# A change to a kernel

A Trainium2 kernel in Tile. Each change is traced through the code before it is run; then its result is given, and at the end why.

## The inputs

From the reference program:

~~~python
D_MODEL = 1024
BATCH = 1
SEQ = 512
DEPTH = 1
D_MIX = D_MODEL
N_MIXERS = 4
GROUP_W = D_MIX // N_MIXERS
HEAD_DIM = 64
N_HEADS_G = GROUP_W // HEAD_DIM
SSD_STATE = 128
SSD_CONV = 4
SSD_CHUNK = 128
RWKV_DECAY_LORA = 32
RWKV_A_LORA = 32
RWKV_GATE_LORA = 64
RWKV_GN_EPS = 64e-5
GLA_DK = GROUP_W // 2
GLA_HEAD_K = GLA_DK // N_HEADS_G
GLA_GATE_LORA = 16
GLA_GATE_TAU = 16.0
GLA_CHUNK = 64
MLSTM_CONV = 4
MLSTM_CHUNK = 64
N_EXPERTS = 32
TOP_K = 4
D_EXPERT = D_MODEL
SWIGLU_LIMIT = 7.0
SWIGLU_ALPHA = 1.702
EXPERT_BLOCK = 128
PLE_DIM = 256
DEEPNORM_ALPHA = (2 * DEPTH) ** 0.25
DEEPNORM_BETA = (8 * DEPTH) ** -0.25
LN_EPS = 1e-5
NORM_EPS = 1e-5
SSD_SPLITS = (GROUP_W, GROUP_W, SSD_STATE, SSD_STATE, N_HEADS_G)
RWKV_SPLITS = (GROUP_W, GROUP_W, GROUP_W, RWKV_DECAY_LORA, RWKV_A_LORA, RWKV_GATE_LORA)
GLA_SPLITS = (GLA_DK, GLA_DK, GROUP_W, GLA_GATE_LORA, GROUP_W)
MLSTM_SPLITS = (GROUP_W, GROUP_W, GROUP_W, N_HEADS_G, N_HEADS_G, GROUP_W)
~~~

The reference program's inputs, by name, type and shape:

~~~text
x: float32 [1, 512, 1024]
p: float32 [1, 1, 512, 256]
w_in: float32 [1, 1024, 3484]
w_out: float32 [1, 1024, 1024]
ln1_g: float32 [1, 1024]
ln1_b: float32 [1, 1024]
ssd_conv_w: float32 [1, 4, 512]
ssd_conv_b: float32 [1, 512]
ssd_a_log: float32 [1, 4]
ssd_dt_bias: float32 [1, 4]
ssd_d: float32 [1, 4]
ssd_norm_g: float32 [1, 256]
rwkv_mu: float32 [1, 896]
rwkv_w0: float32 [1, 256]
rwkv_w_up: float32 [1, 32, 256]
rwkv_a0: float32 [1, 256]
rwkv_a_up: float32 [1, 32, 256]
rwkv_g_up: float32 [1, 64, 256]
rwkv_k_k: float32 [1, 256]
rwkv_k_a: float32 [1, 256]
rwkv_r_k: float32 [1, 4, 64]
rwkv_ln_g: float32 [1, 256]
rwkv_ln_b: float32 [1, 256]
gla_gate_up: float32 [1, 16, 128]
gla_gate_b: float32 [1, 128]
gla_norm_g: float32 [1, 256]
mlstm_conv_w: float32 [1, 4, 512]
mlstm_conv_b: float32 [1, 512]
mlstm_i_b: float32 [1, 4]
mlstm_f_b: float32 [1, 4]
mlstm_norm_g: float32 [1, 256]
router_w: float32 [1, 1024, 32]
router_b: float32 [1, 32]
exp_w_gu: float32 [1, 32, 1024, 2048]
exp_b_gu: float32 [1, 32, 2048]
exp_w_down: float32 [1, 32, 1024, 1024]
exp_b_down: float32 [1, 32, 1024]
ple_gate_w: float32 [1, 1024, 1024]
ple_proj: float32 [1, 256, 1024]
ln2_g: float32 [1, 1024]
ln2_b: float32 [1, 1024]
~~~

## The kernel

This version passes the check below. Parts that the changes do not touch are left out, as marked.

~~~python
import math
from contextlib import ExitStack
import concourse.bass as bass
import concourse.tile as tile
from concourse import mybir
from concourse._compat import with_exitstack
F32 = mybir.dt.float32
F32R = mybir.dt.float32r
BF = mybir.dt.bfloat16
I32 = mybir.dt.int32
U32 = mybir.dt.uint32
AF = mybir.ActivationFunctionType
ALU = mybir.AluOpType
PSUM = bass.MemoryType.PSUM
DRAM = bass.MemoryType.DRAM
ALPHA = 2.0 ** 0.25
T = 512
D = 1024
E = 32
NT = 4
KT = 8
C0 = math.exp(-0.5)
SLOTS = {"rb": 14, "xh": 8, "wr": 2, "wh": 2, "wl": 2, "zb": 5, "zc": 7, "yy": 2, "rc": 4, "rd": 7, "mc": 6, "md": 4}
BANKS = {"r": 3, "o": 1, "p": 2, "m": 2}
RING2 = 9
BLOCKS = ["lora", "rk0", "rk1", "rr0", "rr1", "rv0", "rv1", "small", "sx0", "sx1", "sB", "sC",
          "mq0", "mq1", "mk0", "mk1", "gq", "gk"]
BI = {n: i for i, n in enumerate(BLOCKS)}
GROUPS = ["sz", "go", "mv", "gv", "mo"]
GI = {n: i for i, n in enumerate(GROUPS)}
PV = {}
def _pv(name, n):
    PV[name] = (sum(w for _, w in PV.values()), n)
for _n, _w in (("mu", 7), ("w0", 2), ("a0", 2), ("kk", 2), ("ka", 2), ("rk", 2), ("lng", 2), ("lnb", 2),
               ("scw", 16), ("scb", 4), ("ggb", 1), ("mcw", 16), ("mcb", 4)):
    _pv(_n, _w)
NPV = sum(w for _, w in PV.values())
@with_exitstack
def tile_hybrid_trunk(ctx: ExitStack, tc: tile.TileContext, A, out, dbg=None):
    nc = tc.nc
    v, s, g, pe, sy = nc.vector, nc.scalar, nc.gpsimd, nc.tensor, nc.sync
    const = ctx.enter_context(tc.tile_pool(name="const", bufs=1))
    dram = ctx.enter_context(tc.tile_pool(name="dram", bufs=1, space=DRAM))
    ident = const.tile([128, 128], F32, name="ident")
    g.memset(ident, 1.0)
    g.affine_select(out=ident, in_=ident, compare_op=ALU.is_equal, fill=0.0, base=0,
                    pattern=[[-1, 128]], channel_multiplier=1)
    ones = const.tile([128, 128], F32, name="ones")
    v.memset(ones, 1.0)
    tri = const.tile([128, 128], F32, name="tri")
    g.affine_select(out=tri, in_=ones, compare_op=ALU.is_ge, fill=0.0, base=0,
                    pattern=[[1, 128]], channel_multiplier=-1)
    x1d = dram.tile([T, D], F32, name="x1d")
    accd = dram.tile([T + 128, D], F32, name="accd")
    ovt = dram.tile([128, E + 2], F32, name="ovt")
    ove = dram.tile([128, 1], I32, name="ove")
    R = {
        "rankm": const.tile([128, NT, E], F32, name="rankm"),
        "aux": const.tile([128, NT, E, 6], BF, name="aux"),
        "cnt": const.tile([128, E], F32, name="cnt"),
        "biasd": dram.tile([96, 3 * D], BF, name="biasd"),
        "sel": const.tile([96, E], BF, name="sel"),
        "iota": const.tile([128, 128], BF, name="iota"),
        "trash": const.tile([128, 1], F32, name="trash"),
    }
    rbp = ctx.enter_context(tc.tile_pool(name="rbp", bufs=1))
    with ExitStack() as mix:
        mixers(tc, nc, A, rbp, dram, mix, ident, ones, tri, x1d, accd, R, dbg)
    if dbg is not None and "acc" not in dbg:
        return
    moe(ctx, tc, nc, A, ident, rbp, R, x1d, accd, ovt, ove, out, dbg)
def _rsqrt(nc, pool, y, x, scale, eps, name):
    v = nc.vector
    z, a = pool.tile(y.shape, F32, name=name + "z"), pool.tile(y.shape, F32, name=name + "a")
    yi = y.bitcast(I32)
    v.tensor_scalar(z, x, scale, eps, op0=ALU.mult, op1=ALU.add)
    v.tensor_scalar(yi, z.bitcast(I32), 1, None, op0=ALU.arith_shift_right)
    v.tensor_scalar(yi, yi, -1.0, 1597463007.0, op0=ALU.mult, op1=ALU.add)
    for _ in range(3):
        v.scalar_tensor_tensor(a, y, -0.5, y, op0=ALU.mult, op1=ALU.mult)
        v.tensor_mul(a, a, z)
        v.scalar_tensor_tensor(y, a, 1.5, y, op0=ALU.add, op1=ALU.mult)
def mixers(tc, nc, A, rbp, dram, mix, ident, ones, tri, x1d, accd, R, dbg):
    v, s, g, pe, sy = nc.vector, nc.scalar, nc.gpsimd, nc.tensor, nc.sync
    mp = mix.enter_context(tc.tile_pool(name="mp", bufs=1))
    wk = mix.enter_context(tc.tile_pool(name="wk", bufs=1))
    pg = mix.enter_context(tc.tile_pool(name="pg", bufs=1, space=PSUM))
    def tl(tag, shape, name, dtype=F32):
        return (rbp if tag == "rb" else wk).tile(shape, dtype, name=name, tag=tag, bufs=SLOTS[tag])
    def ps(tag, name):
        return pg.tile([128, 512], F32, name=name, tag=tag, bufs=BANKS[tag])
    def mm(o, l, r, start=True, stop=True, **kw):
        pe.matmul(o, l, r, start=start, stop=stop, **kw)
    def flat(t):
        return t.rearrange("p a b -> p (a b)")
    W2 = [128, 2, 512]
    def split(src, shape, name, hi="wh", lo="wl", raw="wr"):
        w = tl(raw, shape, name)
        sy.dma_start(w, src)
        wh, wl = tl(hi, shape, name + "h", F32R), tl(lo, shape, name + "l", F32R)
        s.activation(wh, w, AF.Copy)
        v.tensor_sub(wl, w, wh.bitcast(F32))
        return wh, wl
    def wsplit(i):
        return split(A["wA"][i], [128, KT, 128], "w")
    w0 = wsplit(0)
    x2 = [split(A["xT"][:, 2 * h:2 * h + 2], W2, f"x{h}", "xh", "xh", "zb") for h in range(4)]
    xh, xl = [x[0] for x in x2], [x[1] for x in x2]
    pv = mp.tile([128, NPV], F32, name="pv")
    tv = mp.tile([128, 16], F32, name="tv")
    up = mp.tile([128, 256], F32, name="up")
    gup = mp.tile([128, 128], F32, name="gup")
    gv = mp.tile([128, 4, 256], F32, name="gv")
# ... lines 114 to 117 left out
    def P(name, i=0, t=pv):
        o, n = PV[name]
        assert i < n
        return t[:, o + i:o + i + 1]
    omu = mp.tile([128, 7], F32, name="omu")
    v.tensor_scalar(omu, pv[:, 0:7], -1.0, 1.0, op0=ALU.mult, op1=ALU.add)
    pvh = mp.tile([128, NPV], F32, name="pvh")
    v.tensor_scalar(pvh, pv, 0.5, None, op0=ALU.mult)
    H = lambda name, i=0: P(name, i, pvh)
    kb = mp.tile([128, 2], F32, name="kb")
# ... lines 128 to 136 left out
    m64 = mp.tile([128, 2, 64], F32, name="m64")
# ... lines 138 to 143 left out
    mbd = mp.tile([128, 128], F32, name="mbd")
    g.tensor_copy(mbd, tri)
    g.memset(mbd[0:64, 64:128], 0.0)
    def proj(name):
        i = BI[name]
        wh, wl = w0 if i == 0 else wsplit(i)
        p = ps("p", "pj")
        n = 0
        for a, b in ((wh, xh), (wl, xh), (wh, xl)):
            for k in range(KT):
                mm(p, a[:, k], b[k // 2][:, k % 2], start=(n == 0), stop=(n == 3 * KT - 1))
                n += 1
        return p
    def projt(name):
        i = GI[name]
        w = [split(A["wT"][i, h], [128, 4, 256], "w") for h in range(2)]
        for c in range(NT):
            tk = slice(128 * c, 128 * c + 128)
            p = ps("p", "pt")
            n = 0
            for a, b in ((0, xh), (1, xh), (0, xl)):
                for k in range(KT):
                    mm(p[:, 0:256], b[k // 2][:, k % 2, tk], w[k // 4][a][:, k % 4], start=(n == 0), stop=(n == 3 * KT - 1))
                    n += 1
            yield p[:, 0:256]
    Y = {}
    def finish_tm(name, k, i, y, tag, pt="m"):
        if k // 2 not in Y:
            Y[k // 2] = (tl(tag, W2, name + "h", F32R), tl(tag, W2, name + "l", F32R))
# ... lines 173 to 180 left out
        if dbg is not None and name in dbg:
            sy.dma_start(dbg[name][128 * i:128 * i + 128], y)
    def rsqrt(y, x, scale, eps, name):
        _rsqrt(nc, mp, y, x, scale, eps, name)
    def shift_mix(p, i, dst):
        s.activation(dst, p, AF.Copy, scale=omu[:, i:i + 1])
        v.scalar_tensor_tensor(dst[:, 1:], p[:, :511], P("mu", i), dst[:, 1:], op0=ALU.mult, op1=ALU.add)
    HP = [(j, p, slice(64 * p, 64 * p + 64)) for j in range(2) for p in range(2)]
    def rwkv():
# ... lines 190 to 213 left out
        ep, em, eex = tl("rb", W2, "ep"), tl("rb", W2, "em"), sgw
        s.activation(ep, cs, AF.Exp, scale=-C0 / 2)
# ... lines 216 to 231 left out
        AR = [tl("rb", [128, 8, 2, 64], f"AR{j}") for j in range(2)]
        KB = [tl("rb", [128, 8, 2, 64], f"KB{j}") for j in range(2)]
# ... lines 234 to 238 left out
        pend = mp.tile([128, 2, 8, 1], F32, name="pend")
# ... lines 240 to 245 left out
            v.scalar_tensor_tensor(rr_[:, j], rr_[:, j], P("rk", j), kp[:, j], op0=ALU.mult, op1=ALU.mult)
        G = [tl("rb", [128, 2, 4, 2, 64], f"G{i}") for i in range(NT)]
        gd = dram.tile([2, NT, 2, 4, 32, 32], F32, name="gd")
# ... lines 249 to 288 left out
        td = [dram.tile([2, 2, 32, 512], F32, name=f"td{n}") for n in range(2)]
        for t_, src in zip(td, (Tx, Tn)):
            sy.dma_start(t_.rearrange("q d b n -> (q d b) n"), flat(src))
        AQ = tl("rb", [128, 32, 32], "AQ")
# ... lines 293 to 312 left out
        SS = mp.tile([128, 2, 2, 2, 64], F32, name="SS")
        g.memset(SS, 0.0)
        SP = mp.tile([128, 2, 64], F32, name="SP")
        def turned(c):
            tk = slice(64 * c, 64 * c + 64)
            KT_, VU = tl("rd", [128, 256], "KT"), tl("rd", [128, 4, 64], "VU")
            p_ = ps("o", "kT")
            for j in range(2):
                pe.transpose(p_[:, 128 * j:128 * j + 128], KB[j][:, c].rearrange("p a b -> p (a b)"), ident)
                pe.transpose(p_[0:64, 256 + 128 * j:384 + 128 * j], rv_[:, j, tk], ident)
            s.activation(KT_, p_[:, 0:256], AF.Copy)
            s.activation(VU[0:64].rearrange("p a b -> p (a b)"), p_[0:64, 256:512], AF.Copy)
            return KT_, VU
        ahead = turned(0)
        for c in range(8):
            i, cc = c // 2, c % 2
            S0, S1 = SS[:, c % 2], SS[:, (c + 1) % 2]
            KT_, VU = ahead
            if c < 7:
                ahead = turned(c + 1)
            W = tl("rd", [128, 4, 64], "W")
# ... lines 334 to 366 left out
            mu = mp.tile([128, 3, 4], F32, name=f"rmu{i}")
# ... lines 368 to 392 left out
    def conv(name, w, b, i, t=None):
        p = proj(name)
        t, th = t or tl("zc", [128, 512], "c_" + name), tl("rc" if t else "mc", [128, 512], "th")
        s.activation(t, p, AF.Identity, scale=H(w, 4 * i + 3), bias=H(b, i))
        for d in (1, 2, 3):
            v.scalar_tensor_tensor(t[:, d:], p[:, :512 - d], H(w, 4 * i + 3 - d), t[:, d:], op0=ALU.mult, op1=ALU.add)
        s.activation(th, t, AF.Tanh)
        v.scalar_tensor_tensor(t, th, 1.0, t, op0=ALU.add, op1=ALU.mult)
        return t
    Z = {}
    q8 = lambda n: mp.tile([128, NT, 8], F32, name=n)
    q4 = lambda n: mp.tile([128, NT, 4], F32, name=n)
    def bc4(ap):
        return ap[:, None].to_broadcast([128, NT, 4])
    def group(name, fn, tag="zb"):
        t_ = Z[name] = tl(tag, [128, NT, 256], "z_" + name)
        for i, p in enumerate(projt(name)):
            if fn == "value":
                s.activation(t_[:, i], p, AF.Copy)
            else:
                s.activation(t_[:, i], p, AF.Tanh, scale=0.5)
            if fn == "silu":
                v.scalar_tensor_tensor(t_[:, i], t_[:, i], 1.0, p, op0=ALU.add, op1=ALU.mult)
    def small():
# ... lines 417 to 447 left out
        s.activation(ge, p, AF.Abs, bias=P("ggb"))
        s.activation(ge, ge, AF.Exp, scale=-1.0)
        s.activation(ge, ge, AF.Ln, bias=kb[:, 1:2])
# ... lines 451 to 455 left out
        Z["la"], Z["ge"], Z["eq"] = la, ge, eq
    def wide(src, name, tag="mc"):
        t = tl(tag, [128, NT, 4, 32], name)
        g.memset(t, 0.0)
        v.tensor_copy(t[:, :, :, 0], src)
        return t.rearrange("p i h c -> p i (h c)")
    def rows_of(src, name, pt, tag):
        w = wide(src, name + "w", tag)
        p = ps(pt, name)
        for c in range(NT):
            pe.transpose(p[:, 128 * c:128 * c + 128], w[:, c], ident)
        return p
    def cols_of(rows, name, pt):
        p = ps(pt, name)
        for c in range(NT):
            pe.transpose(p[:, 128 * c:128 * c + 128], rows[:, 128 * c:128 * c + 128], ident)
        return p.rearrange("p (i h c) -> p i h c", i=NT, h=4)[:, :, :, 0]
    h64_ = lambda t: t.rearrange("p (h d) -> p h d", d=64)
    def ssd():
        sp = Z["sp"]
        xs, Bf, Cf = Z["xs"], Z["Bf"], Z["Cf"]
        sA, adt = mp.tile([128, 4], F32, name="sA"), q4("adt")
# ... lines 478 to 482 left out
        ac = mp.tile([128, 2, NT, 4], F32, name="ac")
# ... lines 484 to 496 left out
        prev = mp.tile([128, 2, 4, 64], F32, name="prev")
        for c in range(NT):
# ... lines 499 to 540 left out
            sq, sr = tl("md", [128, 256], "sq"), mp.tile([128, 2], F32, name=f"srs{c}")
# ... lines 542 to 545 left out
    def mlstm():
# ... lines 547 to 558 left out
        for i in reversed(range(NT)):
# ... lines 560 to 579 left out
            rd = mp.tile([128, 5, 4], F32, name=f"rd{i}")
# ... lines 581 to 597 left out
    def gla():
# ... lines 599 to 630 left out
        for c in range(NT):
# ... lines 632 to 652 left out
            gr = mp.tile([128, 2, 4], F32, name=f"grs{c}")
# ... lines 654 to 659 left out
    def biases():
        zr = tl("mc", [128, 512], "zr")
        g.memset(zr, 0.0)
        for h in range(2):
            sy.dma_start(accd[T:, 512 * h:512 * h + 512], zr)
        it = tl("md", [128, 128], "it", I32)
        g.iota(it, pattern=[[1, 128]], base=0, channel_multiplier=0)
        v.tensor_copy(R["iota"], it)
        g.iota(it[:, 0:1], pattern=[[1, 1]], base=T, channel_multiplier=1)
        v.tensor_copy(R["trash"], it[:, 0:1])
        for q in range(3):
            v.tensor_copy(R["sel"][32 * q:32 * q + 32], ident[32 * q:32 * q + 32, 32 * q:32 * q + 32])
        for c in range(6):
            cc = slice(512 * c, 512 * c + 512)
            b0, bb = tl("mc", [96, 512], "b0"), tl("md", [96, 512], "bb", BF)
            for q in range(3):
                sy.dma_start(b0[32 * q:32 * q + 32], A["bias"][:, cc])
            s.activation(bb, b0, AF.Copy)
            for n in (64, 32):
                g.tensor_sub(b0[0:n], b0[0:n], bb[0:n])
                s.activation(bb[0:n], b0[0:n], AF.Copy)
            sy.dma_start(R["biasd"][:, cc], bb)
    late = dbg is None or "x1" in dbg or "acc" in dbg
    xt, L = [], {}
    def residual():
        for n in ("ln1_g", "ln1_b"):
            L[n] = tl("zb", [128, D], n)
            sy.dma_start(L[n], A[n].to_broadcast([128, D]))
        L["rw"] = tl("mc", [128, KT, E], "rw")
        sy.dma_start(L["rw"], A["rw"])
        L["rb"] = mp.tile([128, E], F32, name="rb")
        sy.dma_start(L["rb"], A["rb"].to_broadcast([128, E]))
        for i in range(NT):
            xt.append(tl("xh", [128, D], f"xt{i}"))
            sy.dma_start(xt[i], A["xt"][:, i])
            s.activation(xt[i], xt[i], AF.Copy, scale=ALPHA)
    def mixed(i, h, kq, w):
        (wh, wl), (yh, yl) = w, Y[kq]
        tk = slice(128 * i, 128 * i + 128)
        p = ps("p", "mix")
        for kk in range(2):
            mm(p, yh[:, kk, tk], wh[:, kk], start=(kk == 0), stop=False)
            mm(p, yl[:, kk, tk], wh[:, kk], start=False, stop=False)
            mm(p, yh[:, kk, tk], wl[:, kk], start=False, stop=(kk == 1))
        hs = slice(512 * h, 512 * h + 512)
        v.tensor_add(xt[i][:, hs], xt[i][:, hs], p)
    def wout(h, kq, *tags):
        return split(A["wO"][h, kq], [128, 2, 512], "wo", *tags)
    def outproj(kq):
        for h in range(2):
            w = wout(h, kq)
            for i in reversed(range(NT)):
                mixed(i, h, kq, w)
    lgt = tl("md", [128, NT, E], "lgt")
    mx = mp.tile([128, NT, 8], F32, name="mx")
    mi = mp.tile([128, NT, 8], U32, name="mi")
    st = mp.tile([128, NT, 2, 6], F32, name="st")
    ag = mp.tile([128, NT, 2], F32, name="ag")
    rs = mp.tile([128, NT, 2], F32, name="rs")
    def norm1(i):
        for h in range(2):
            mixed(i, h, 3, w3[h])
            v.bn_stats(st[:, i, h], xt[i][:, 512 * h:512 * h + 512])
        v.bn_aggr(ag[:, i], st[:, i].rearrange("p a b -> p (a b)"))
        rsqrt(rs[:, i, 0:1], ag[:, i, 1:2], 1.0, 1e-5, f"ln{i}")
        for h in range(2):
            hs = slice(512 * h, 512 * h + 512)
            v.scalar_tensor_tensor(xt[i][:, hs], xt[i][:, hs], ag[:, i, 0:1], L["ln1_g"][:, hs],
                                   op0=ALU.subtract, op1=ALU.mult)
            v.scalar_tensor_tensor(xt[i][:, hs], xt[i][:, hs], rs[:, i, 0:1], L["ln1_b"][:, hs],
                                   op0=ALU.mult, op1=ALU.add)
    def router(i):
        xT = tl("zb", [128, KT, 128], "xT")
        for h in range(2):
            p = ps("m", "x1T")
            for k in range(4):
                pe.transpose(p[:, 128 * k:128 * k + 128], xt[i][:, 512 * h + 128 * k:512 * h + 128 * k + 128], ident)
            if h:
                v.tensor_copy(flat(xT[:, 4 * h:4 * h + 4]), p)
            else:
                s.activation(flat(xT[:, 4 * h:4 * h + 4]), p, AF.Copy)
        p = ps("m", "lg")
        for k in range(KT):
            mm(p[:, 0:E], xT[:, k], L["rw"][:, k], start=(k == 0), stop=(k == KT - 1))
        v.tensor_add(lgt[:, i], p[:, 0:E], L["rb"])
        v.max(mx[:, i], lgt[:, i])
        v.max_index(mi[:, i], mx[:, i], lgt[:, i])
        sy.dma_start(x1d[128 * i:128 * i + 128], xt[i])
        if dbg is not None and "acc" not in dbg:
            sy.dma_start(dbg["x1"][128 * i:128 * i + 128], xt[i])
        s.activation(xt[i], xt[i], AF.Copy, scale=ALPHA)
        sy.dma_start(accd[128 * i:128 * i + 128], xt[i])
    rwkv()
    v.tensor_scalar(gv[:, 1:4], gv[:, 1:4], 0.5, None, op0=ALU.mult)
# ... lines 754 to 758 left out
    ssd()
    if late:
        biases()
    group("go", "silu")
    for i in range(NT):
        g.tensor_mul(Z["go"][:, i], Z["go"][:, i], gv[:, 2])
    group("gv", "value")
    gla()
    for nm, i in (("mq", 0), ("mk", 2)):
        Z[nm] = tl("rb", W2, nm)
        for j in range(2):
            conv(f"{nm}{j}", "mcw", "mcb", i + j, Z[nm][:, j])
    Z["mv"] = tl("zb", [128, NT, 4, 65], "mv")
    g.memset(Z["mv"][:, :, :, 64:65], 1.0)
    for i, p in enumerate(projt("mv")):
        s.activation(Z["mv"][:, i, :, 0:64], h64_(p), AF.Copy)
    group("mo", "tanh", "rb")
    if late:
        residual()
        for kq in (0, 2, 1):
            outproj(kq)
        w3 = [wout(h, 3, "rb", "rb") for h in range(2)]
    mlstm()
    if not late:
        return
    for i in reversed(range(NT)):
        norm1(i)
        router(i)
    i32f = mp.tile([128, E], F32, name="i32f")
    v.tensor_copy(i32f, R["iota"][:, 0:E])
    mif = mp.tile([128, NT, 8], F32, name="mif")
    v.tensor_copy(mif, mi)
    gt = mp.tile([128, NT, 4], F32, name="gt")
    gs_ = mp.tile([128, NT, 1], F32, name="gsum")
# ... lines 793 to 805 left out
    mskb = mp.tile([128, NT, E], BF, name="mskb")
# ... lines 807 to 818 left out
    v.tensor_copy(R["cnt"], p[:, 128:128 + E])
    rk = R["rankm"]
    v.scalar_tensor_tensor(rk.rearrange("p a b -> p (a b)"), p[:, 0:NT * E], 1.0, msk.rearrange("p a b -> p (a b)"),
                           op0=ALU.add, op1=ALU.mult)
    v.tensor_scalar(rk, rk, -1.0, None, op0=ALU.add)
    v.tensor_tensor(oh, oh, gt[:, :, :, None].to_broadcast([128, NT, 4, E]), op=ALU.mult)
    gw = tl("rd", [128, NT, E], "gw")
    v.tensor_add(gw, oh[:, :, 0], oh[:, :, 1])
    v.tensor_add(gw, gw, oh[:, :, 2])
    v.tensor_add(gw, gw, oh[:, :, 3])
    aux = R["aux"]
    it2 = mp.tile([128, 1], I32, name="it2")
    g.iota(it2, pattern=[[1, 1]], base=0, channel_multiplier=1)
    for i in range(NT):
        g.memset(aux[:, i, :, 0], 128.0 * i)
    g.tensor_copy(aux[:, :, :, 1], it2[:, :, None].to_broadcast([128, NT, E]))
    g.memset(aux[:, :, :, 2], 1.0)
    for i in range(3):
        v.tensor_copy(aux[:, :, :, 3 + i], gw)
        if i < 2:
            v.tensor_sub(gw, gw, aux[:, :, :, 3 + i])
def moe(ctx, tc, nc, A, ident, rbp, R, x1d, accd, ovt, ove, out, dbg):
    v, s, g, pe, sy = nc.vector, nc.scalar, nc.gpsimd, nc.tensor, nc.sync
    hp = ctx.enter_context(tc.tile_pool(name="hp", bufs=3))
    ep = ctx.enter_context(tc.tile_pool(name="ep", bufs=1))
    ring2 = ctx.enter_context(tc.tile_pool(name="ring2", bufs=RING2))
    main = ExitStack()
    wp = main.enter_context(tc.tile_pool(name="wp", bufs=4))
    dp = main.enter_context(tc.tile_pool(name="dp", bufs=2))
    xp = main.enter_context(tc.tile_pool(name="xp", bufs=1))
    pp = ctx.enter_context(tc.tile_pool(name="pp", bufs=2, space=PSUM))
    pd = ctx.enter_context(tc.tile_pool(name="pd", bufs=1, space=PSUM))
    xg = [xp.tile([128, D], F32, name=f"xg{i}") for i in range(2)]
    for i in range(2):
        g.memset(xg[i], 0.0)
    ixg = ep.tile([128, E], I32, name="ixg")
    ixs = ep.tile([128, E], I32, name="ixs")
    gate = ep.tile([128, E], F32, name="gate")
    def dispatch(es):
        n = len(es)
        p = pp.tile([128, 512], F32, name="tr")
        for a, e in enumerate(es):
            pt = dp.tile([128, NT, 128], BF, name="pt")
            for i in range(NT):
                v.tensor_scalar(pt[:, i], R["iota"], R["rankm"][:, i, e:e + 1], None, op0=ALU.is_equal)
            for i in range(NT):
                pe.matmul(p[:, 8 * a:8 * a + 6], pt[:, i], R["aux"][:, i, e], start=(a == 0 and i == 0),
                          stop=(a == n - 1 and i == NT - 1), skip_group_check=True)
        d = dp.tile([128, 8, 8], F32, name="d")
        v.tensor_copy(d[:, :n, 0:6], p[:, 0:8 * n].rearrange("p (a b) -> p a b", b=8)[:, :, 0:6])
        ec = slice(es[0], es[-1] + 1)
        idf, inv = d[:, :n, 6], d[:, :n, 7]
        v.tensor_add(idf, d[:, :n, 0], d[:, :n, 1])
        v.tensor_scalar(inv, d[:, :n, 2], -1.0, 1.0, op0=ALU.mult, op1=ALU.add)
        v.scalar_tensor_tensor(ixg[:, ec], inv, 4096.0, idf, op0=ALU.mult, op1=ALU.add)
        v.scalar_tensor_tensor(ixs[:, ec], inv, R["trash"], idf, op0=ALU.mult, op1=ALU.add)
        v.tensor_add(d[:, :n, 3], d[:, :n, 3], d[:, :n, 4])
        v.tensor_add(gate[:, ec], d[:, :n, 3], d[:, :n, 5])
    bias = ep.tile([96, 3 * D], BF, name="bias")
    sy.dma_start(bias, R["biasd"])
    turn = [0]
    def weights(src, pools=None):
        n = turn[0] % (SLOTS["rb"] + RING2)
        turn[0] += 1
        if n < SLOTS["rb"] and pools is None:
            w = rbp.tile([128, D], F32, name="w", tag="rb", bufs=SLOTS["rb"])
        else:
            w = ring2.tile([128, D], F32, name="w", tag="r2")
        sy.dma_start(w, src)
        hi, lo = (wp.tile([128, D], F32R, name=x) if pools is None else
                  pools[0].tile([128, D], F32R, name=x, tag=pools[1], bufs=pools[2]) for x in ("wh", "wl"))
        s.activation(hi, w, AF.Copy)
        v.tensor_sub(lo, w, hi.bitcast(F32))
        return hi, lo
    def split(src, shape, nm, pool=None):
        hi = (pool or hp).tile(shape, F32R, name=nm + "h")
        lo = (pool or hp).tile(shape, F32R, name=nm + "l")
        s.activation(hi, src, AF.Copy)
        v.tensor_sub(lo, src, hi.bitcast(F32))
        return hi, lo
    def transposed(src, n, nm):
        p = pp.tile([128, 512], F32, name="tr")
        for k in range(n):
            pe.transpose(p[:, 128 * k:128 * k + 128], src[:, 128 * k:128 * k + 128], ident)
        return split(p[:, :128 * n].rearrange("p (k t) -> p k t", t=128), [128, n, 128], nm)
    def gather(e):
        x = xg[e % 2]
        g.indirect_dma_start(out=x, out_offset=None, in_=x1d,
                             in_offset=bass.IndirectOffsetOnAxis(ap=ixg[:, e:e + 1], axis=0),
                             bounds_check=T - 1, oob_is_err=False)
        return [transposed(x[:, 512 * h:512 * h + 512], 4, "x") for h in range(2)]
    def three(p, a, b, stop):
        (ah, al), (bh, bl) = a, b
        pe.matmul(p, ah, bh, start=False, stop=False)
        pe.matmul(p, al, bh, start=False, stop=False)
        pe.matmul(p, ah, bl, start=False, stop=stop)
    def expert(e, xT):
        sel = R["sel"][:, e:e + 1].to_broadcast([96, 128])
        hT = []
        for h in range(2):
            pgl = [pp.tile([128, 512], F32, name=f"gu{i}") for i in range(2)]
            for i in range(2):
                pe.matmul(pgl[i], sel, bias[:, 1024 * h + 512 * i:1024 * h + 512 * i + 512], start=True, stop=False)
            for k in range(KT):
                w = weights(A["we"][e, 8 * h + k])
                x = [t[:, k % 4] for t in xT[k // 4]]
                for i in range(2):
                    three(pgl[i], x, [t[:, 512 * i:512 * i + 512] for t in w], k == KT - 1)
            a = dp.tile([128, 512], F32, name="a")
            b = dp.tile([128, 512], F32, name="b")
            c = dp.tile([128, 512], F32, name="c")
            v.tensor_scalar(a, pgl[0], 7.0, None, op0=ALU.min)
            s.activation(c, a, AF.Sigmoid, scale=1.702)
            v.tensor_scalar(b, pgl[1], 7.0, -7.0, op0=ALU.min, op1=ALU.max)
            v.scalar_tensor_tensor(b, b, 1.0, a, op0=ALU.add, op1=ALU.mult)
            v.tensor_mul(b, b, c)
            hT.append(transposed(b, 4, "h"))
        po = [pd.tile([128, 512], F32, name=f"dn{i}") for i in range(2)]
        for i in range(2):
            pe.matmul(po[i], sel, bias[:, 2048 + 512 * i:2560 + 512 * i], start=True, stop=False)
        for k in range(KT):
            w = weights(A["we"][e, 16 + k])
            x = [t[:, k % 4] for t in hT[k // 4]]
            for i in range(2):
                three(po[i], x, [t[:, 512 * i:512 * i + 512] for t in w], k == KT - 1)
        y = dp.tile([128, D], F32, name="y")
        for i in range(2):
            s.activation(y[:, 512 * i:512 * i + 512], po[i], AF.Copy, scale=gate[:, e:e + 1])
        g.indirect_dma_start(out=accd, out_offset=bass.IndirectOffsetOnAxis(ap=ixs[:, e:e + 1], axis=0),
                             in_=y, in_offset=None, compute_op=ALU.add)
    def blocks():
        fl, pos, M = (ep.tile([128, 3, E], F32, name=n) for n in ("ofl", "opos", "oM"))
        for b in range(3):
            v.tensor_scalar(fl[:, b], R["cnt"], 128.0 * (b + 1), None, op0=ALU.is_gt)
        f2 = lambda t: t.rearrange("p a b -> p (a b)")
        on = ep.tile([128, 3 * E], F32, name="oon")
        v.memset(on, 1.0)
        v.tensor_tensor_scan(f2(pos), on, f2(fl), 0.0, op0=ALU.mult, op1=ALU.add)
        tot = ep.tile([128, 1], I32, name="otot")
        v.tensor_copy(tot, pos[:, 2, E - 1:E])
        v.tensor_scalar(pos, pos, R["trash"], float(T - 1), op0=ALU.subtract, op1=ALU.add)
        v.scalar_tensor_tensor(M, pos, 0.0, fl, op0=ALU.is_equal, op1=ALU.mult)
        tab = ep.tile([128, E + 2], F32, name="otab")
        v.tensor_add(tab[:, 0:E], M[:, 0], M[:, 1])
        v.tensor_add(tab[:, 0:E], tab[:, 0:E], M[:, 2])
        for b in range(3):
            v.tensor_scalar(M[:, b], M[:, b], 128.0 * (b + 1), None, op0=ALU.mult)
        v.tensor_reduce(tab[:, E:E + 1], f2(M), axis=mybir.AxisListType.X, op=ALU.add)
        idx = ep.tile([128, E], F32, name="oidx")
        v.tensor_copy(idx, R["iota"][:, 0:E])
        v.tensor_mul(idx, idx, tab[:, 0:E])
        v.tensor_reduce(tab[:, E + 1:E + 2], idx, axis=mybir.AxisListType.X, op=ALU.add)
        ei = ep.tile([128, 1], I32, name="oei")
        v.tensor_copy(ei, tab[:, E + 1:E + 2])
        sy.dma_start(ovt, tab)
        sy.dma_start(ove, ei)
        row = ep.tile([1, 128], I32, name="orow")
        sy.dma_start(row, ove.rearrange("p o -> o p"))
        return tot, row
    def overflow():
        with tc.tile_pool(name="ov", bufs=1) as ov:
            n = nc.values_load(tot[0:1, 0:1], min_val=0, max_val=16)
            with tc.For_i(0, n, 1) as j:
                e = nc.values_load(row[0:1, bass.ds(j, 1)], engines=[mybir.EngineType.SP], min_val=0, max_val=E - 1)
                tab = ov.tile([128, E + 2], F32, name="tab")
                sy.dma_start(tab, ovt[bass.ds(j, 1)].to_broadcast([128, E + 2]))
                w32 = ov.tile([128, NT, E], F32, name="w32")
                rk = ov.tile([128, NT, 4], F32, name="rk")
                oneh = tab[:, None, 0:E].to_broadcast([128, NT, E])
                v.tensor_tensor(w32, R["rankm"], oneh, op=ALU.mult)
                v.tensor_reduce(rk[:, :, 0], w32, axis=mybir.AxisListType.X, op=ALU.add)
                v.tensor_scalar(rk[:, :, 0], rk[:, :, 0], tab[:, E:E + 1], None, op0=ALU.subtract)
                for q in range(3):
                    v.tensor_tensor(w32, R["aux"][:, :, :, 3 + q], oneh, op=ALU.mult)
                    v.tensor_reduce(rk[:, :, 1 + q], w32, axis=mybir.AxisListType.X, op=ALU.add)
                ax = ov.tile([128, NT, 6], BF, name="ax")
                v.tensor_copy(ax[:, :, 0:3], R["aux"][:, :, 0, 0:3])
                v.tensor_copy(ax[:, :, 3:6], rk[:, :, 1:4])
                pt = ov.tile([128, NT, 128], BF, name="pt")
                p = pp.tile([128, 512], F32, name="tr")
                for i in range(NT):
                    v.tensor_scalar(pt[:, i], R["iota"], rk[:, i, 0:1], None, op0=ALU.is_equal)
                    pe.matmul(p[:, 0:6], pt[:, i], ax[:, i], start=(i == 0), stop=(i == NT - 1))
                d = ov.tile([128, 8], F32, name="d")
                gi_, si_ = (ov.tile([128, 1], I32, name=m) for m in ("gi", "si"))
                v.tensor_copy(d[:, 0:6], p[:, 0:6])
                v.tensor_add(d[:, 6:7], d[:, 0:1], d[:, 1:2])
                v.tensor_scalar(d[:, 7:8], d[:, 2:3], -1.0, 1.0, op0=ALU.mult, op1=ALU.add)
                v.scalar_tensor_tensor(gi_, d[:, 7:8], 4096.0, d[:, 6:7], op0=ALU.mult, op1=ALU.add)
                v.scalar_tensor_tensor(si_, d[:, 7:8], R["trash"], d[:, 6:7], op0=ALU.mult, op1=ALU.add)
                v.tensor_add(d[:, 3:4], d[:, 3:4], d[:, 4:5])
                v.tensor_add(d[:, 3:4], d[:, 3:4], d[:, 5:6])
                x = ov.tile([128, D], F32, name="x")
                g.memset(x, 0.0)
                g.indirect_dma_start(out=x, out_offset=None, in_=x1d,
                                     in_offset=bass.IndirectOffsetOnAxis(ap=gi_, axis=0),
                                     bounds_check=T - 1, oob_is_err=False)
                def turned(src, n, name):
                    t = ov.tile([128, n, 128], F32, name=name)
                    for h in range(n // 4):
                        p = pp.tile([128, 512], F32, name="tr")
                        for k in range(4):
                            pe.transpose(p[:, 128 * k:128 * k + 128], src[:, 512 * h + 128 * k:512 * h + 128 * k + 128],
                                         ident)
                        v.tensor_copy(t[:, 4 * h:4 * h + 4].rearrange("p a b -> p (a b)"), p)
                    return t
                def product(ps, xT, u, o):
                    for k in range(KT):
                        wt = ov.tile([128, D], F32, name="wt", bufs=4)
                        sy.dma_start(wt[:, None], A["we"][bass.ds(e, 1), u + k].rearrange("o p n -> p o n"))
                        for i in range(2):
                            pe.matmul(ps[i], xT[:, k], wt[:, 512 * i:512 * i + 512], start=(k == 0), stop=(k == KT - 1))
                    bb = ov.tile([128, 2, 512], F32, name="bb")
                    sy.dma_start(bb.rearrange("p a b -> p (a b)"), A["bias"][bass.ds(e, 1), o:o + D].to_broadcast([128, D]))
                    for i in range(2):
                        v.tensor_add(bb[:, i], bb[:, i], ps[i])
                    return bb
                xT = turned(x, KT, "xT")
                act = ov.tile([128, D], F32, name="act")
                for h in range(2):
                    ps = [pp.tile([128, 512], F32, name=f"gu{i}") for i in range(2)]
                    gl = product(ps, xT, 8 * h, D * h)
                    a, b = gl[:, 0], gl[:, 1]
                    hs_ = act[:, 512 * h:512 * h + 512]
                    v.tensor_scalar(a, a, 7.0, None, op0=ALU.min)
                    s.activation(hs_, a, AF.Sigmoid, scale=1.702)
                    v.tensor_scalar(b, b, 7.0, -7.0, op0=ALU.min, op1=ALU.max)
                    v.scalar_tensor_tensor(b, b, 1.0, a, op0=ALU.add, op1=ALU.mult)
                    v.tensor_mul(hs_, hs_, b)
                hT = turned(act, KT, "hT")
                ps = [pd.tile([128, 512], F32, name=f"dn{i}") for i in range(2)]
                y = product(ps, hT, 16, 2 * D)
                y = y.rearrange("p a b -> p (a b)")
                v.tensor_scalar(y, y, d[:, 3:4], None, op0=ALU.mult)
                g.indirect_dma_start(out=accd, out_offset=bass.IndirectOffsetOnAxis(ap=si_, axis=0),
                                     in_=y, in_offset=None, compute_op=ALU.add)
    groups = [[0], [1]] + [list(range(a, min(a + 6, E))) for a in range(2, E, 6)]
    gi = {grp[0]: grp for grp in groups}
    dispatch(gi[0])
    xT = gather(0)
    dispatch(gi[1])
    dispatch(gi[2])
    tot, row = blocks()
    for e in range(E):
        nxt = gather(e + 1) if e + 1 < E else None
        if e + 3 in gi and e + 3 > 2:
            dispatch(gi[e + 3])
        expert(e, xT)
        xT = nxt
    main.close()
    tp = ctx.enter_context(tc.tile_pool(name="tp", bufs=1))
    ppt = [tp.tile([128, D], F32, name=f"pp{i}") for i in range(NT)]
    l2 = [tp.tile([128, D], F32, name=n) for n in ("l2g", "l2b")]
    for t_, n in zip(l2, ("ln2_g", "ln2_b")):
        sy.dma_start(t_, A[n].to_broadcast([128, D]))
    first, rest = (rbp, "rb", SLOTS["rb"]), (ring2, "r2", RING2)
    pT = weights(A["pT"], first)
    pw = [weights(A["pproj"][k], first) for k in range(2)]
    wg = [weights(A["pgw"][k], first if k < SLOTS["rb"] // 2 - 3 else rest) for k in range(KT)]
    for i in range(NT):
        tk = slice(128 * i, 128 * i + 128)
        for h in range(2):
            p = pp.tile([128, 512], F32, name=f"gu{h}")
            n = slice(512 * h, 512 * h + 512)
            for k in range(2):
                (ph, pl), (wh, wl) = [t[:, 512 * k + 128 * i:512 * k + 128 * i + 128] for t in pT], [t[:, n] for t in pw[k]]
                pe.matmul(p, ph, wh, start=(k == 0), stop=False)
                pe.matmul(p, pl, wh, start=False, stop=False)
                pe.matmul(p, ph, wl, start=False, stop=(k == 1))
            s.activation(ppt[i][:, n], p, AF.Copy)
    overflow()
    tl = ctx.enter_context(tc.tile_pool(name="tl", bufs=1))
    hs = []
    for i in range(NT):
        hs.append(tl.tile([128, D], F32, name=f"h{i}"))
        sy.dma_start(hs[i], accd[128 * i:128 * i + 128])
        if dbg is not None and "acc" in dbg:
            sy.dma_start(dbg["acc"][128 * i:128 * i + 128], hs[i])
    for i in range(NT):
        hT = [transposed(hs[i][:, 512 * h:512 * h + 512], 4, "x") for h in range(2)]
        st = tl.tile([128, 2, 6], F32, name="st", bufs=2)
        for h in range(2):
            p = pp.tile([128, 512], F32, name=f"gu{h}")
# ... lines 1102 to 1107 left out
            a = tl.tile([128, 512], F32, name="sg", bufs=2)
# ... lines 1109 to 1112 left out
        ag = tl.tile([128, 4], F32, name="ag", bufs=2)
# ... lines 1114 to 1120 left out
_INS = ['x', 'p', 'w_in', 'w_out', 'ln1_g', 'ln1_b', 'ssd_conv_w', 'ssd_conv_b', 'ssd_a_log', 'ssd_dt_bias', 'ssd_d',
# ... lines 1122 to 1125 left out
_OUTS = [((1, 512, 1024), 'float32')]
# ... lines 1127 to 1178 left out
def kernel(**inputs):
# ... lines 1180 to 1185 left out
    arrays, A = {}, {}
    for name, a in _lay_out({n: inputs[n] for n in _INS}).items():
        arrays[f"in_{name}_dram"] = a
        A[name] = nc.dram_tensor(f"in_{name}_dram", a.shape, _mybir.dt.from_np(a.dtype), kind="ExternalInput").ap()
    outs = []
    for i, (shape, dtype) in enumerate(_OUTS):
        dt = _mybir.dt.from_np(_np.dtype(dtype))
        outs.append(nc.dram_tensor(f"out_{i}_dram", shape, dt, kind="ExternalOutput").ap())
# ... lines 1194 to 1198 left out
~~~

## The check

Each version is built for the chip and then run in the instruction-level simulator with its race detector on. The run must end, and the outputs must be finite and agree with the reference within bounds. A version can fail by a data race, a semaphore race, a deadlock, NaN or inf, wrong values, a read of memory that it has not written, or a refusal by the build. The simulator fills memory that was never written with NaN and refuses most reads of bytes that still belong to an earlier tile. Tile gives a tile its slot at its first write; tiles of one tag take their slots in the order in which the code first writes them, while other ready work may be reordered; a deadlock over slots is found when the kernel is built. The race detector takes semaphore waits and drains, with what follows from them, as order. Queue order serves between TensorE's matmuls and transposes, except in the row-tile case below; on another engine it does not order a compute instruction's write after an earlier compute instruction's read, whatever the distance. It also counts as data races, when nothing orders them, two engines on one PSUM bank and 32-partition quadrant, reads included; two matmuls from different row tiles of one tiling mode into one bank and quadrant; and two Pool instructions in which different Q7 cores both read or both write the same 16 partitions, the cores being counted from each operand's start partition. A wait on an engine's compute instruction covers its earlier compute instructions. Most reads of SBUF or PSUM bytes last written under another tensor's name are refused, padding included.

## Change 1, to the kernel above

~~~diff
--- before.py
+++ after.py
@@ -20,9 +20,10 @@
 NT = 4
 KT = 8
 C0 = math.exp(-0.5)
-SLOTS = {"rb": 14, "xh": 8, "wr": 2, "wh": 2, "wl": 2, "zb": 5, "zc": 7, "yy": 2, "rc": 4, "rd": 7, "mc": 6, "md": 4}
+SLOTS = {"rb": 14, "xh": 8, "wr": 2, "wh": 2, "wl": 2, "zb": 4, "zc": 7, "yy": 2, "rc": 4, "rd": 6, "mc": 6, "md": 4}
 BANKS = {"r": 3, "o": 1, "p": 2, "m": 2}
-RING2 = 9
+RING2 = 6
+EMPTY = 4096.0
 BLOCKS = ["lora", "rk0", "rk1", "rr0", "rr1", "rv0", "rv1", "small", "sx0", "sx1", "sB", "sC",
           "mq0", "mq1", "mk0", "mk1", "gq", "gk"]
 BI = {n: i for i, n in enumerate(BLOCKS)}
@@ -56,16 +57,16 @@
     ove = dram.tile([128, 1], I32, name="ove")
     R = {
         "rankm": const.tile([128, NT, E], F32, name="rankm"),
-        "aux": const.tile([128, NT, E, 6], BF, name="aux"),
+        "aux": const.tile([128, NT, E, 5], BF, name="aux"),
         "cnt": const.tile([128, E], F32, name="cnt"),
         "biasd": dram.tile([96, 3 * D], BF, name="biasd"),
         "sel": const.tile([96, E], BF, name="sel"),
         "iota": const.tile([128, 128], BF, name="iota"),
         "trash": const.tile([128, 1], F32, name="trash"),
     }
-    rbp = ctx.enter_context(tc.tile_pool(name="rbp", bufs=1))
+    rbp = ctx.enter_context(tc.tile_pool(name="rbp", bufs=1, side="right"))
     with ExitStack() as mix:
-        mixers(tc, nc, A, rbp, dram, mix, ident, ones, tri, x1d, accd, R, dbg)
+        mixers(tc, nc, A, rbp, dram, mix, ctx, ident, ones, tri, x1d, accd, R, dbg)
     if dbg is not None and "acc" not in dbg:
         return
     moe(ctx, tc, nc, A, ident, rbp, R, x1d, accd, ovt, ove, out, dbg)
@@ -80,13 +81,15 @@
         v.scalar_tensor_tensor(a, y, -0.5, y, op0=ALU.mult, op1=ALU.mult)
         v.tensor_mul(a, a, z)
         v.scalar_tensor_tensor(y, a, 1.5, y, op0=ALU.add, op1=ALU.mult)
-def mixers(tc, nc, A, rbp, dram, mix, ident, ones, tri, x1d, accd, R, dbg):
+def mixers(tc, nc, A, rbp, dram, mix, ctx, ident, ones, tri, x1d, accd, R, dbg):
     v, s, g, pe, sy = nc.vector, nc.scalar, nc.gpsimd, nc.tensor, nc.sync
     mp = mix.enter_context(tc.tile_pool(name="mp", bufs=1))
     wk = mix.enter_context(tc.tile_pool(name="wk", bufs=1))
+    early = ExitStack()
+    wz = early.enter_context(tc.tile_pool(name="wz", bufs=1, side="right"))
     pg = mix.enter_context(tc.tile_pool(name="pg", bufs=1, space=PSUM))
     def tl(tag, shape, name, dtype=F32):
-        return (rbp if tag == "rb" else wk).tile(shape, dtype, name=name, tag=tag, bufs=SLOTS[tag])
+        return {"rb": rbp, "zb": wz, "zc": wz}.get(tag, wk).tile(shape, dtype, name=name, tag=tag, bufs=SLOTS[tag])
     def ps(tag, name):
         return pg.tile([128, 512], F32, name=name, tag=tag, bufs=BANKS[tag])
     def mm(o, l, r, start=True, stop=True, **kw):
@@ -683,7 +686,7 @@
     xt, L = [], {}
     def residual():
         for n in ("ln1_g", "ln1_b"):
-            L[n] = tl("zb", [128, D], n)
+            L[n] = tl("xh", [128, D], n)
             sy.dma_start(L[n], A[n].to_broadcast([128, D]))
         L["rw"] = tl("mc", [128, KT, E], "rw")
         sy.dma_start(L["rw"], A["rw"])
@@ -729,7 +732,7 @@
             v.scalar_tensor_tensor(xt[i][:, hs], xt[i][:, hs], rs[:, i, 0:1], L["ln1_b"][:, hs],
                                    op0=ALU.mult, op1=ALU.add)
     def router(i):
-        xT = tl("zb", [128, KT, 128], "xT")
+        xT = tl("wh", [128, KT, 128], "xT")
         for h in range(2):
             p = ps("m", "x1T")
             for k in range(4):
@@ -764,11 +767,16 @@
         g.tensor_mul(Z["go"][:, i], Z["go"][:, i], gv[:, 2])
     group("gv", "value")
     gla()
+    early.close()
+    R["bias"] = ctx.enter_context(tc.tile_pool(name="bp", bufs=1, side="right")).tile([96, 3 * D], BF, name="bias")
+    R["ring2"] = ctx.enter_context(tc.tile_pool(name="ring2", bufs=RING2, side="right"))
+    if late:
+        sy.dma_start(R["bias"], R["biasd"])
     for nm, i in (("mq", 0), ("mk", 2)):
         Z[nm] = tl("rb", W2, nm)
         for j in range(2):
             conv(f"{nm}{j}", "mcw", "mcb", i + j, Z[nm][:, j])
-    Z["mv"] = tl("zb", [128, NT, 4, 65], "mv")
+    Z["mv"] = mp.tile([128, NT, 4, 65], F32, name="mv")
     g.memset(Z["mv"][:, :, :, 64:65], 1.0)
     for i, p in enumerate(projt("mv")):
         s.activation(Z["mv"][:, i, :, 0:64], h64_(p), AF.Copy)
@@ -830,20 +838,18 @@
     it2 = mp.tile([128, 1], I32, name="it2")
     g.iota(it2, pattern=[[1, 1]], base=0, channel_multiplier=1)
     for i in range(NT):
-        g.memset(aux[:, i, :, 0], 128.0 * i)
+        g.memset(aux[:, i, :, 0], 128.0 * i - EMPTY)
     g.tensor_copy(aux[:, :, :, 1], it2[:, :, None].to_broadcast([128, NT, E]))
-    g.memset(aux[:, :, :, 2], 1.0)
     for i in range(3):
-        v.tensor_copy(aux[:, :, :, 3 + i], gw)
+        v.tensor_copy(aux[:, :, :, 2 + i], gw)
         if i < 2:
-            v.tensor_sub(gw, gw, aux[:, :, :, 3 + i])
+            v.tensor_sub(gw, gw, aux[:, :, :, 2 + i])
 def moe(ctx, tc, nc, A, ident, rbp, R, x1d, accd, ovt, ove, out, dbg):
     v, s, g, pe, sy = nc.vector, nc.scalar, nc.gpsimd, nc.tensor, nc.sync
+    ring2, bias = R["ring2"], R["bias"]
+    ep = ctx.enter_context(tc.tile_pool(name="ep", bufs=1))
     hp = ctx.enter_context(tc.tile_pool(name="hp", bufs=3))
-    ep = ctx.enter_context(tc.tile_pool(name="ep", bufs=1))
-    ring2 = ctx.enter_context(tc.tile_pool(name="ring2", bufs=RING2))
     main = ExitStack()
-    wp = main.enter_context(tc.tile_pool(name="wp", bufs=4))
     dp = main.enter_context(tc.tile_pool(name="dp", bufs=2))
     xp = main.enter_context(tc.tile_pool(name="xp", bufs=1))
     pp = ctx.enter_context(tc.tile_pool(name="pp", bufs=2, space=PSUM))
@@ -854,28 +860,26 @@
     ixg = ep.tile([128, E], I32, name="ixg")
     ixs = ep.tile([128, E], I32, name="ixs")
     gate = ep.tile([128, E], F32, name="gate")
-    def dispatch(es):
+    def dispatch(es, pool=None):
         n = len(es)
         p = pp.tile([128, 512], F32, name="tr")
         for a, e in enumerate(es):
-            pt = dp.tile([128, NT, 128], BF, name="pt")
+            pt = (pool or dp).tile([128, NT, 128], BF, name="pt")
             for i in range(NT):
                 v.tensor_scalar(pt[:, i], R["iota"], R["rankm"][:, i, e:e + 1], None, op0=ALU.is_equal)
             for i in range(NT):
-                pe.matmul(p[:, 8 * a:8 * a + 6], pt[:, i], R["aux"][:, i, e], start=(a == 0 and i == 0),
+                pe.matmul(p[:, 8 * a:8 * a + 5], pt[:, i], R["aux"][:, i, e], start=(a == 0 and i == 0),
                           stop=(a == n - 1 and i == NT - 1), skip_group_check=True)
-        d = dp.tile([128, 8, 8], F32, name="d")
-        v.tensor_copy(d[:, :n, 0:6], p[:, 0:8 * n].rearrange("p (a b) -> p a b", b=8)[:, :, 0:6])
+        d = (pool or dp).tile([128, 8, 8], F32, name="d")
+        v.tensor_copy(d[:, :n, 0:5], p[:, 0:8 * n].rearrange("p (a b) -> p a b", b=8)[:, :, 0:5])
         ec = slice(es[0], es[-1] + 1)
-        idf, inv = d[:, :n, 6], d[:, :n, 7]
-        v.tensor_add(idf, d[:, :n, 0], d[:, :n, 1])
-        v.tensor_scalar(inv, d[:, :n, 2], -1.0, 1.0, op0=ALU.mult, op1=ALU.add)
-        v.scalar_tensor_tensor(ixg[:, ec], inv, 4096.0, idf, op0=ALU.mult, op1=ALU.add)
-        v.scalar_tensor_tensor(ixs[:, ec], inv, R["trash"], idf, op0=ALU.mult, op1=ALU.add)
-        v.tensor_add(d[:, :n, 3], d[:, :n, 3], d[:, :n, 4])
-        v.tensor_add(gate[:, ec], d[:, :n, 3], d[:, :n, 5])
-    bias = ep.tile([96, 3 * D], BF, name="bias")
-    sy.dma_start(bias, R["biasd"])
+        v.scalar_tensor_tensor(ixg[:, ec], d[:, :n, 0], EMPTY, d[:, :n, 1], op0=ALU.add, op1=ALU.add)
+        return d, n, ec
+    def dispatched(d, n, ec):
+        v.scalar_tensor_tensor(d[:, :n, 5], d[:, :n, 0], EMPTY, d[:, :n, 1], op0=ALU.add, op1=ALU.add)
+        v.tensor_scalar(ixs[:, ec], d[:, :n, 5], R["trash"], None, op0=ALU.min)
+        v.tensor_add(d[:, :n, 2], d[:, :n, 2], d[:, :n, 3])
+        v.tensor_add(gate[:, ec], d[:, :n, 2], d[:, :n, 4])
     turn = [0]
     def weights(src, pools=None):
         n = turn[0] % (SLOTS["rb"] + RING2)
@@ -883,7 +887,7 @@
         if n < SLOTS["rb"] and pools is None:
             w = rbp.tile([128, D], F32, name="w", tag="rb", bufs=SLOTS["rb"])
         else:
-            w = ring2.tile([128, D], F32, name="w", tag="r2")
+            w = ring2.tile([128, D], F32, name="w", tag="r2", bufs=RING2)
         sy.dma_start(w, src)
         hi, lo = (wp.tile([128, D], F32R, name=x) if pools is None else
                   pools[0].tile([128, D], F32R, name=x, tag=pools[1], bufs=pools[2]) for x in ("wh", "wl"))
@@ -901,12 +905,12 @@
         for k in range(n):
             pe.transpose(p[:, 128 * k:128 * k + 128], src[:, 128 * k:128 * k + 128], ident)
         return split(p[:, :128 * n].rearrange("p (k t) -> p k t", t=128), [128, n, 128], nm)
-    def gather(e):
-        x = xg[e % 2]
-        g.indirect_dma_start(out=x, out_offset=None, in_=x1d,
+    def load(e):
+        g.indirect_dma_start(out=xg[e % 2], out_offset=None, in_=x1d,
                              in_offset=bass.IndirectOffsetOnAxis(ap=ixg[:, e:e + 1], axis=0),
                              bounds_check=T - 1, oob_is_err=False)
-        return [transposed(x[:, 512 * h:512 * h + 512], 4, "x") for h in range(2)]
+    def turned(e):
+        return [transposed(xg[e % 2][:, 512 * h:512 * h + 512], 4, "x") for h in range(2)]
     def three(p, a, b, stop):
         (ah, al), (bh, bl) = a, b
         pe.matmul(p, ah, bh, start=False, stop=False)
@@ -989,31 +993,30 @@
                 v.tensor_reduce(rk[:, :, 0], w32, axis=mybir.AxisListType.X, op=ALU.add)
                 v.tensor_scalar(rk[:, :, 0], rk[:, :, 0], tab[:, E:E + 1], None, op0=ALU.subtract)
                 for q in range(3):
-                    v.tensor_tensor(w32, R["aux"][:, :, :, 3 + q], oneh, op=ALU.mult)
+                    v.tensor_tensor(w32, R["aux"][:, :, :, 2 + q], oneh, op=ALU.mult)
                     v.tensor_reduce(rk[:, :, 1 + q], w32, axis=mybir.AxisListType.X, op=ALU.add)
-                ax = ov.tile([128, NT, 6], BF, name="ax")
-                v.tensor_copy(ax[:, :, 0:3], R["aux"][:, :, 0, 0:3])
-                v.tensor_copy(ax[:, :, 3:6], rk[:, :, 1:4])
+                ax = ov.tile([128, NT, 5], BF, name="ax")
+                v.tensor_copy(ax[:, :, 0:2], R["aux"][:, :, 0, 0:2])
+                v.tensor_copy(ax[:, :, 2:5], rk[:, :, 1:4])
                 pt = ov.tile([128, NT, 128], BF, name="pt")
                 p = pp.tile([128, 512], F32, name="tr")
                 for i in range(NT):
                     v.tensor_scalar(pt[:, i], R["iota"], rk[:, i, 0:1], None, op0=ALU.is_equal)
-                    pe.matmul(p[:, 0:6], pt[:, i], ax[:, i], start=(i == 0), stop=(i == NT - 1))
+                    pe.matmul(p[:, 0:5], pt[:, i], ax[:, i], start=(i == 0), stop=(i == NT - 1))
                 d = ov.tile([128, 8], F32, name="d")
                 gi_, si_ = (ov.tile([128, 1], I32, name=m) for m in ("gi", "si"))
-                v.tensor_copy(d[:, 0:6], p[:, 0:6])
-                v.tensor_add(d[:, 6:7], d[:, 0:1], d[:, 1:2])
-                v.tensor_scalar(d[:, 7:8], d[:, 2:3], -1.0, 1.0, op0=ALU.mult, op1=ALU.add)
-                v.scalar_tensor_tensor(gi_, d[:, 7:8], 4096.0, d[:, 6:7], op0=ALU.mult, op1=ALU.add)
-                v.scalar_tensor_tensor(si_, d[:, 7:8], R["trash"], d[:, 6:7], op0=ALU.mult, op1=ALU.add)
+                v.tensor_copy(d[:, 0:5], p[:, 0:5])
+                v.scalar_tensor_tensor(d[:, 5:6], d[:, 0:1], EMPTY, d[:, 1:2], op0=ALU.add, op1=ALU.add)
+                v.tensor_copy(gi_, d[:, 5:6])
+                v.tensor_scalar(si_, d[:, 5:6], R["trash"], None, op0=ALU.min)
+                v.tensor_add(d[:, 3:4], d[:, 2:3], d[:, 3:4])
                 v.tensor_add(d[:, 3:4], d[:, 3:4], d[:, 4:5])
-                v.tensor_add(d[:, 3:4], d[:, 3:4], d[:, 5:6])
                 x = ov.tile([128, D], F32, name="x")
                 g.memset(x, 0.0)
                 g.indirect_dma_start(out=x, out_offset=None, in_=x1d,
                                      in_offset=bass.IndirectOffsetOnAxis(ap=gi_, axis=0),
                                      bounds_check=T - 1, oob_is_err=False)
-                def turned(src, n, name):
+                def turn_(src, n, name):
                     t = ov.tile([128, n, 128], F32, name=name)
                     for h in range(n // 4):
                         p = pp.tile([128, 512], F32, name="tr")
@@ -1033,7 +1036,7 @@
                     for i in range(2):
                         v.tensor_add(bb[:, i], bb[:, i], ps[i])
                     return bb
-                xT = turned(x, KT, "xT")
+                xT = turn_(x, KT, "xT")
                 act = ov.tile([128, D], F32, name="act")
                 for h in range(2):
                     ps = [pp.tile([128, 512], F32, name=f"gu{i}") for i in range(2)]
@@ -1045,7 +1048,7 @@
                     v.tensor_scalar(b, b, 7.0, -7.0, op0=ALU.min, op1=ALU.max)
                     v.scalar_tensor_tensor(b, b, 1.0, a, op0=ALU.add, op1=ALU.mult)
                     v.tensor_mul(hs_, hs_, b)
-                hT = turned(act, KT, "hT")
+                hT = turn_(act, KT, "hT")
                 ps = [pd.tile([128, 512], F32, name=f"dn{i}") for i in range(2)]
                 y = product(ps, hT, 16, 2 * D)
                 y = y.rearrange("p a b -> p (a b)")
@@ -1054,15 +1057,21 @@
                                      in_=y, in_offset=None, compute_op=ALU.add)
     groups = [[0], [1]] + [list(range(a, min(a + 6, E))) for a in range(2, E, 6)]
     gi = {grp[0]: grp for grp in groups}
-    dispatch(gi[0])
-    xT = gather(0)
-    dispatch(gi[1])
-    dispatch(gi[2])
+    with tc.tile_pool(name="d0", bufs=1) as d0:
+        s0 = dispatch(gi[0], d0)
+        load(0)
+        dispatched(*s0)
+    wp = main.enter_context(tc.tile_pool(name="wp", bufs=4))
+    xT = turned(0)
+    dispatched(*dispatch(gi[1]))
+    dispatched(*dispatch(gi[2]))
     tot, row = blocks()
     for e in range(E):
-        nxt = gather(e + 1) if e + 1 < E else None
+        if e + 1 < E:
+            load(e + 1)
+            nxt = turned(e + 1)
         if e + 3 in gi and e + 3 > 2:
-            dispatch(gi[e + 3])
+            dispatched(*dispatch(gi[e + 3]))
         expert(e, xT)
         xT = nxt
     main.close()
@@ -1071,10 +1080,10 @@
     l2 = [tp.tile([128, D], F32, name=n) for n in ("l2g", "l2b")]
     for t_, n in zip(l2, ("ln2_g", "ln2_b")):
         sy.dma_start(t_, A[n].to_broadcast([128, D]))
-    first, rest = (rbp, "rb", SLOTS["rb"]), (ring2, "r2", RING2)
-    pT = weights(A["pT"], first)
-    pw = [weights(A["pproj"][k], first) for k in range(2)]
-    wg = [weights(A["pgw"][k], first if k < SLOTS["rb"] // 2 - 3 else rest) for k in range(KT)]
+    places = [(rbp, "rb", SLOTS["rb"])] * (SLOTS["rb"] // 2)
+    places += [(tp, "tw", 4)] * 2 + [(ring2, "r2", RING2)] * 2
+    pT, *pw = [weights(src, places.pop(0)) for src in (A["pT"], A["pproj"][0], A["pproj"][1])]
+    wg = [weights(A["pgw"][k], places.pop(0)) for k in range(KT)]
     for i in range(NT):
         tk = slice(128 * i, 128 * i + 128)
         for h in range(2):
~~~

### Trace

1. The diff, in order.
- Constants: `zb` 5 to 4, `rd` 7 to 6, `RING2` 9 to 6, new `EMPTY = 4096.0`.
- `aux` goes from 6 to 5 columns; `rbp` moves to `side="right"`; `mixers` receives `ctx`.
- New pool `wz` (right) holds tags `zb` and `zc`.
- `ln1_g`/`ln1_b` move to `xh`; the router's `xT` moves to `wh`.
- After `gla()`, `early.close()`, then pools `bp` and `ring2` open on the right, with the bias load; `mv` moves to `mp`.
- `aux` column 0 carries `128.0 * i - EMPTY`; the ones column goes.
- `moe`: `ep` before `hp`, `wp` opened late, `dispatch` split into `dispatch`/`dispatched`, `gather` into `load`/`turned`.
- `overflow` follows the new columns; the tail's weight places are redistributed.

2. Index values. `aux[:, i, :, 0]` is -4096, -3968, -3840, -3712. These are 32, 31, 30 and 29 times 128, so bf16 holds them exactly. A hit at i=3, partition 5 gives d0=-3712, d1=5, and `ixg` = -3712+4096+5 = 389, which is 3*128+5. An empty slot gives 0+4096+0 = 4096, above `bounds_check=T - 1`, so its row is skipped as before.

3. Scatter index. Is the minimum with `R["trash"]` right? `trash` is iota with base T, that is 512+p. A real id is at most 511 and wins; 4096 loses to 512+p, at most 639, and `accd` has T+128 = 640 rows. The operand is a [128, 1] fp32 pointer scalar in SBUF, which VectorE takes, and the fp32 results are exact integers for the I32 output.

4. Gate columns. The three parts of `gw` are written at `2 + i`, columns 2, 3, 4. `dispatched` adds 2+3, then 4. Only 0:5 of each 8-column group is written by the matmuls, and the copy takes `[:, :, 0:5]`. Column 5 of `d` is written before `tensor_scalar` reads it. No unwritten column is read.

5. PSUM accumulation in `dispatch`. `start` is set only for a=0, i=0. The Trainium skill's PSUM page says the first flagged matmul clears the whole bank's bits, and later ones without the flag overwrite where clear and add where set. Group a=5 starts at column 40, finds clear bits, overwrites at i=0 and adds for i=1..3. The narrower width does not alter that.

6. Order of dispatch and load. `load(0)` follows `dispatch(gi[0], d0)`, which writes `ixg[:, 0]`. At e=0, `load(1)` has group [1]; at e=1, `load(2)` has group [2..7]. Group 8 is dispatched at e=5 and first loaded at e=7; group 26 at e=23, loaded at e=25. `ixs` and `gate` are written by `dispatched` in the same trip. At e=31 nothing is loaded and the stale `nxt` is never used.

7. `d0` and `wp`. Does `weights` see `wp`? It is a closure variable, assigned before `expert(0, xT)` first calls `weights`. `dispatched(*s0)` runs inside the `with`, so `s0`'s tile is still in an open pool. `main` holds `dp`, `xp`, `wp`, with `d0` opened and closed between the last two, which is stack order.

8. Weight ring. `turn % 20` sends 0..13 to `rb` and 14..19 to six `r2` slots. Each raw tile is free after its split, so the sequence drains.

9. Tail places. There are 7 `rb` pairs, 2 `tw` pairs and 2 `r2` pairs: 11, for 3 + 8 weights. `rb` needs 14 of 14, `tw` 4 of 4. In `r2`, `wg[6]` leaves hi and lo; `wg[7]` adds a raw tile and two more: at most 5 live of 6. Could a fixed rotation trap it? The older tail put 12 allocations, 8 of them lasting, through 9 slots, which works only with slots taken as they become free. Five in six then closes.

10. Space after `early.close()`. `wz` is 4*4096 + 7*2048 = 30720 bytes where `zc` tiles are [128, 512] as printed; `bp` is 6144 and `ring2` 24576, together 30720. In the mixers, `zb` fell from 5 slots of 4160 to 4 of 4096, saving 4416, against 4160 for `mv` in `mp`; `rd` and `aux` shrink as well. In the tail `tp` grows 16 KiB, `ring2` shrinks 12 KiB. A rough sum with `ov` open is const 4, `rbp` 56, `bp` 6, `ring2` 24, `ep` 3, `hp` 24, `tp` 40, `ov` about 38: 195 KiB against about 208 usable.

11. Uses of `zb`/`zc` after the close. `conv` for `mq`/`mk` passes `t`, so `tl("zc", ...)` is not evaluated; its `th` takes `rc`. `group("mo", "tanh", "rb")` names `rb`. `mv`, `L` and `xT` were moved. `go` and `gv` are values for `gla`, which precedes the close. Tags in `mlstm` and lines 793 to 818 are left out and are not guessed.

12. New residents of `xh`. Eight tiles hold `xh`/`xl`; their last printed read is `projt("mo")`, before `residual()`. Two `L` tiles and four `xt` need 6 of 8 slots, each 4 KiB. No printed circle arises.

13. Router `xT` in `wh`. Its two slots are last held by `outproj(1)`'s two weights, whose readers need Y[1] and `xt`. `w3` uses `rb`. Trips i=3, 2, 1, 0 alternate, each freed by the `lg` matmuls. Both halves of `xT` are written before `L["rw"]` multiplies it.

14. `rd` at 6. In the rwkv loop at c=0, `KT`, `VU`, the next `KT`, `VU` and `W` are 5 live. Lines 334 to 366 are left out; one further tile fits, and nothing printed shows two. At c=7 no next pair is made. This is unresolved but not shown to fail.

15. Bias. `biases()` writes `biasd` before the load into `R["bias"]`; Tile tracks that DRAM tile and the release of `wz`'s bytes. `expert` reads the same tile under that name, all 96 rows and 3*D columns.

16. `overflow`. `ax[:, :, 0:2]` and `2:5` fill all five columns. `d` 3 becomes d2+d3, then plus d4, and scales `y`. `gi_` is 4096 for empties, `si_` the minimum. The rename to `turn_` covers both calls.

17. Weighing. No printed line yields a fault. The riskiest new access is the bias and ring bytes laid over `wz`, closed by `early.close()` after `gla()` with the later printed `zb`/`zc` uses moved. The residual risk is `rd` in the omitted lines. The forecast is that the version passes.

Verdict before the run: it passes the check (chance of passing: 72 in 100).

### Result

The version passed the check.

## Why change 1 passed

A near version deadlocked:

~~~text
DeadlockException: Deadlock detected!
Tile wl_15816 (needed by I-15818, InstTensorTensor from kernel.py::895) is waiting for a slot of tag 'r2' of pool 'ring2' (bufs=6); all of that tag's slots are held by w_15813, wh_15803, wh_15809, wh_15815, wl_15804, wl_15810.
Tile xh_16351 (needed by I-16353, InstActivation from kernel.py::900) is waiting for a slot of tag 'xh' (without tag= or offset=, a tile's tag is its name) of pool 'hp' (bufs=3); all of that tag's slots are held by xh_16149, xh_16250, xh_16342.
[cut]
~~~

From that version to this one:

~~~diff
--- before.py
+++ after.py
@@ -1081,8 +1081,8 @@
     for t_, n in zip(l2, ("ln2_g", "ln2_b")):
         sy.dma_start(t_, A[n].to_broadcast([128, D]))
-    first, rest = (rbp, "rb", SLOTS["rb"]), (ring2, "r2", RING2)
-    pT = weights(A["pT"], first)
-    pw = [weights(A["pproj"][k], first) for k in range(2)]
-    wg = [weights(A["pgw"][k], first if k < SLOTS["rb"] // 2 - 3 else rest) for k in range(KT)]
+    places = [(rbp, "rb", SLOTS["rb"])] * (SLOTS["rb"] // 2)
+    places += [(tp, "tw", 4)] * 2 + [(ring2, "r2", RING2)] * 2
+    pT, *pw = [weights(src, places.pop(0)) for src in (A["pT"], A["pproj"][0], A["pproj"][1])]
+    wg = [weights(A["pgw"][k], places.pop(0)) for k in range(KT)]
     for i in range(NT):
         tk = slice(128 * i, 128 * i + 128)
~~~

The riskiest place is the tail of `moe`, where `RING2` falls from 9 to 6 while split weights must stay resident for the final loop. `weights` with `pools` given always takes its raw tile `w` from `ring2`, tag `r2`, and puts `hi` and `lo` in the named place. `places` gives seven pairs to `rb` (14 of 14 slots), two pairs to `tw` (4 of 4), and two to `r2`. So only 4 of `r2`'s tiles last, and the last split needs 5 slots of 6, its own `w` included.

The near version kept `rest`: `k < SLOTS["rb"] // 2 - 3` sends `wg[0]` to `wg[3]` to `rb` and `wg[4]` to `wg[7]` to `r2`. That is 8 lasting tiles in 6 slots. Its message shows the jam: `r2` is held by three `wh`, two `wl` and raw `w_15813`, while `wl_15816` waits. By the code these are likely two finished pairs and the third weight's `w` and `wh`. The raw tile cannot be freed, since the `tensor_sub` that reads it last must write the missing `wl`. The `xh_16351` wait in `hp` is likely a consequence.

The rule comes from the message and the code: when all of the tag's slots are held and none of them can be freed before the waiting tile is written, the build stops. The earlier passing kernel was protected by nine slots: 8 lasting tiles plus one raw.

On a chip. No chip run of this version is shown, and a pass in the simulator leaves that open.

The trace in hindsight. Step 9 decided it: 7 `rb`, 2 `tw` and 2 `r2` pairs for 11 weights, with a need of 5 slots in 6. One of its numbers is false: "12 allocations, 8 of them lasting, through 9 slots". With `pools` given, all 11 raw tiles go through `r2`, so the older tail made 19 allocations, 8 lasting; the new one makes 15, 4 lasting. The conclusion stands.

Step 14 rested on left-out lines; the pass settles that six `rd` slots suffice in this build. It also settles that the space sums of step 10 fit, and that the left-out lines in step 11 break nothing in the checked run.

To carry over. When a ring is made smaller, count the tiles that stay resident in it plus the raw tile that the last split still reads, for every phase that uses the ring and not only for the main loop.
